# A change to a kernel

A Trainium2 kernel in Tile for eight cores. Each change is traced through the code before it is run; then its result is given, and at the end why.

## The inputs

From the reference program:

~~~python
D_MODEL = 2048
BATCH = 1
SEQ = 1024
DEPTH = 1
ATT_HEADS = 8
ATT_QK_DIM = 64
ATT_V_DIM = 2 * ATT_QK_DIM
D_ATT = ATT_HEADS * ATT_V_DIM
D_ATT_QK = ATT_HEADS * 2 * ATT_QK_DIM
Q_BLOCK = 128
D_SSM = D_MODEL // 2
SSM_GROUP = 16
SSM_GROUPS = D_SSM // SSM_GROUP
SSM_STATE = 64
DT_MIN = 1e-3
DT_MAX = 1e-1
IN_SIZES = (D_ATT_QK, D_ATT_QK, D_ATT, D_ATT, D_SSM, D_SSM, D_MODEL, D_MODEL)
N_IN = sum(IN_SIZES)
RMS_EPS = 1e-6
kernel_name = "hybrid_diffattn_s5_gated_block"
~~~

The reference program's inputs, by name, type and shape, before any split over the cores:

~~~text
x: bfloat16 [1, 1024, 2048]
ln_gain: bfloat16 [1, 2048]
w_in: bfloat16 [1, 2048, 10240]
q_norm_gain: bfloat16 [1, 64]
k_norm_gain: bfloat16 [1, 64]
lambda_q1: bfloat16 [1, 64]
lambda_k1: bfloat16 [1, 64]
lambda_q2: bfloat16 [1, 64]
lambda_k2: bfloat16 [1, 64]
subln_gain: bfloat16 [1, 128]
ssm_lambda_re: bfloat16 [1, 64, 64]
ssm_lambda_im: bfloat16 [1, 64, 64]
ssm_log_dt: bfloat16 [1, 64]
ssm_b_re: bfloat16 [1, 64, 64, 16]
ssm_b_im: bfloat16 [1, 64, 64, 16]
ssm_c_re: bfloat16 [1, 64, 16, 64]
ssm_c_im: bfloat16 [1, 64, 16, 64]
ssm_d: bfloat16 [1, 1024]
w_glu: bfloat16 [1, 1024, 1024]
b_glu: bfloat16 [1, 1024]
w_proj_att: bfloat16 [1, 1024, 2048]
w_proj_ssm: bfloat16 [1, 1024, 2048]
w_out: bfloat16 [1, 2048, 2048]
~~~

## The kernel

This version passes the check below.

~~~python
import math
import concourse.bass as bass
import concourse.tile as tile
from concourse import mybir
from concourse.libnrt import PhysicalAddress, get_dma_mask_from_physical
from concourse.libnrt_rust import logical_to_physical_core_id
from concourse.masks import make_identity
F32 = mybir.dt.float32
BF = mybir.dt.bfloat16
H16 = mybir.dt.float16
AF = mybir.ActivationFunctionType
OP = mybir.AluOpType
AX = mybir.AxisListType
P = 128
GROUPS = [list(range(8))]
EPS = 1e-6
GLU_AT = 8
def input_shard_spec():
    E = ("core_a", "core_b", "hbm")
    return {
        "x": (None, E, None),
        "ssm_lambda_re": (None, E, None),
        "ssm_lambda_im": (None, E, None),
        "ssm_log_dt": (None, E),
        "ssm_b_re": (None, E, None, None),
        "ssm_b_im": (None, E, None, None),
        "ssm_c_re": (None, E, None, None),
        "ssm_c_im": (None, E, None, None),
        "ssm_d": (None, E),
        "w_glu": (None, None, E),
        "b_glu": (None, E),
        "w_proj_att": (None, None, E),
        "w_proj_ssm": (None, None, E),
    }
def kernel(tc, ins, outs):
    nc = tc.nc
    V, S, G, T, SY = nc.vector, nc.scalar, nc.gpsimd, nc.tensor, nc.sync
    x, w_in, w_out = ins["x"], ins["w_in"], ins["w_out"]
    out = outs[0]
    from contextlib import ExitStack
    es = ExitStack()
    with es:
        per = es.enter_context(tc.sbuf_pool(name="per", bufs=1))
        rot = es.enter_context(tc.sbuf_pool(name="rot", bufs=2))
        dram = es.enter_context(tc.tile_pool(name="dram", bufs=1, space=bass.MemoryType.DRAM))
        psum = es.enter_context(tc.psum_pool(name="psum", bufs=2))
        def mm_ps(shape, dt=F32):
            return psum.tile(shape, dt, name="mm", tag="mm")
        def tr_ps(shape, dt, i):
            return psum.tile(shape, dt, name="tr%d" % i, tag="tr%d" % i, bufs=1)
        def s_ps(shape, dt, i):
            return psum.tile(shape, dt, name="s%d" % i, tag="s%d" % i, bufs=1)
        wp = es.enter_context(tc.sbuf_pool(name="wp", bufs=1, side="right"))
        wuz = wp.tile([P, 2, 16, 128], BF, name="wuz", tag="wuz")
        wu, wz = wuz[:, 0], wuz[:, 1]
        wga = wp.tile([P, 16, 256], BF, name="wga", tag="wga")
        wq = wp.tile([P, 16, 512], BF, name="wq", tag="wq")
        wgs = wp.tile([P, 16, 256], BF, name="wgs", tag="wgs")
        xTs = [wp.tile([P, 8, 4, P], H16, name="xT%d" % i, tag="xT%d" % i) for i in range(4)]
        def xm(kt, h):
            return xTs[kt // 4][:, h * 4:(h + 1) * 4, kt % 4, :]
        def xb(kt, b):
            return xTs[kt // 4][:, b, kt % 4, :]
        def load_w(dst, base, width, col=0):
            src = w_in[0, :, bass.ds(pid * width + base, width)].rearrange("(k p) c -> p k c", p=P)
            return SY.dma_start(out=dst[:, :, col:col + width], in_=src)
        def load_wu(half):
            src = w_in[0, half * 1024:(half + 1) * 1024, bass.ds(pid * 128 + 4096, 128)]
            return SY.dma_start(out=wu[:, half * 8:half * 8 + 8, :], in_=src.rearrange("(k p) c -> p k c", p=P))
        def load_wga(q):
            src = w_in[0, q * 512:(q + 1) * 512, bass.ds(pid * 256 + 6144, 256)]
            return SY.dma_start(out=wga[:, q * 4:q * 4 + 4, :], in_=src.rearrange("(k p) c -> p k c", p=P))
        tmp_es = ExitStack()
        sp = tmp_es.enter_context(tc.sbuf_pool(name="sp", bufs=1))
        sp2 = sp
        own = per.tile([P, 4, 2048], BF, name="own", tag="g1")
        xo, sqj = own[:, 0, :], own[:, 3, :]
        ho = own[:, 1, :].bitcast(H16)
        hT = own[:, 2, :].bitcast(H16).rearrange("p (k t) -> p k t", t=P)
        man_es = ExitStack()
        man_es.enter_context(tc.manual_schedule(engines={
            mybir.EngineType.PE, mybir.EngineType.Pool, mybir.EngineType.Activation,
            mybir.EngineType.DVE, mybir.EngineType.SP}))
        for q in range(4):
            SY.dma_start(out=xo[:, q * 512:(q + 1) * 512], in_=x[0, :, q * 512:(q + 1) * 512])
        gain_b = sp.tile([16, P], BF, name="gain_b")
        SY.dma_start(out=gain_b[:], in_=ins["ln_gain"][0].rearrange("(k p) -> k p", p=P))
        pid = SY.partition_id()
        par = sp.tile([P, 2, 4], BF, name="par")
        ldt = sp.tile([P, 4], BF, name="ldt")
        ident = per.tile([P, P], F32, name="ident")
        id_h = per.tile([P, P], H16, name="id_h")
        id_b = per.tile([P, P], BF, name="id_b")
        mhalf = per.tile([P, 4], F32, name="mhalf")
        io9 = sp.tile([P, 9], F32, name="io9")
        io24 = sp.tile([P, 24], F32, name="io24")
        WT = sp.tile([P, 8, 128], BF, name="WT")
        TP = sp.tile([P, 8, 128], BF, name="TP")
        mask = per.tile([P, P], BF, name="mask")
        bri = sp.tile([P, 2, 4, 16], BF, name="bri")
        cnat = sp.tile([P, 2, 2, 64], BF, name="cnat")
        dsk = sp.tile([16, 8, 16], BF, name="dsk")
        lam4 = sp.tile([P, 4, 64], BF, name="lam4")
        qkg_b = per.tile([P, 4], BF, name="qkg_b")
        wglu = per.tile([P, 8, 128], BF, name="wglu")
        load_wu(0)
        load_wga(0)
        def load_att_small():
          for i, n in enumerate(("q_norm_gain", "k_norm_gain")):
            for c in range(2):
                SY.dma_start(out=qkg_b[c * 64:(c + 1) * 64, i:i + 1], in_=ins[n][0].unsqueeze(1))
          SY.dma_start(out=qkg_b[:, 2:3], in_=ins["subln_gain"][0].unsqueeze(1))
          SY.dma_start(out=qkg_b[:, 3:4], in_=ins["b_glu"][0].unsqueeze(1))
          for i, n in enumerate(("lambda_q1", "lambda_k1", "lambda_q2", "lambda_k2")):
            SY.dma_start(out=lam4[:, i, :], in_=ins[n][0].partition_broadcast(P))
        V.memset(mhalf[:], -0.5)
        warm = sp.tile([P, 512], BF, name="warm")
        V.memset(warm[:], 0.0)
        make_identity(nc, ident[:])
        G.tensor_copy(id_b[:], ident[:])
        G.tensor_copy(id_h[:], ident[:])
        G.iota(io9[:], [[1, 9]], base=0, channel_multiplier=0, allow_small_or_imprecise_dtypes=True)
        G.iota(io24[:, 0:16], [[8, 16]], base=0, channel_multiplier=0, allow_small_or_imprecise_dtypes=True)
        G.iota(io24[:, 16:24], [[1, 8]], base=1, channel_multiplier=0, allow_small_or_imprecise_dtypes=True)
        for i, n in enumerate(("ssm_lambda_re", "ssm_lambda_im")):
            G.dma_start(out=par[:, i, :], in_=ins[n][0].rearrange("(j g) p -> (g p) j", g=2))
        for g2 in range(2):
            G.dma_start(
                out=ldt[g2 * 64:(g2 + 1) * 64, :],
                in_=ins["ssm_log_dt"][0].rearrange("(j g) -> g j", g=2)[g2].partition_broadcast(64),
            )
        gain = per.tile([P, 16], F32, name="gain")
        ss4 = per.tile([P, 4], F32, name="ss4")
        rs1 = per.tile([P, 1], F32, name="rs1")
        u_bf = sp.tile([P, 8, 128], BF, name="u_bf", tag="uy")
        S.activation(rs1[:], mhalf[:, 0:1], AF.Sqrt, scale=-1.0)
        def qs(q):
            return slice(q * 512, (q + 1) * 512)
        for q in range(4):
            if q % 2:
                S.activation(sqj[:, qs(q)], xo[:, qs(q)], AF.Square, accum_out=ss4[:, q:q + 1])
            else:
                V.scalar_tensor_tensor(sqj[:, qs(q)], xo[:, qs(q)], 1.0, xo[:, qs(q)], OP.mult, OP.mult,
                                       accum_out=ss4[:, q:q + 1])
        wps_ = mm_ps([P, 512])
        def warm_up(n):
            for _ in range(n):
                T.matmul(wps_[:], warm[:, 0:P], warm[:], start=True, stop=True)
        warm_up(7)
        gps = tr_ps([P, 16], BF, 0)
        T.transpose(gps[:], gain_b[:], id_b[0:16, 0:16])
        warm_up(4)
        V.tensor_reduce(rs1[:], ss4[:], AX.X, OP.add)
        V.tensor_scalar(rs1[:], rs1[:], 1.0 / 2048, EPS, OP.mult, OP.add)
        V.reciprocal(rs1[:], rs1[:])
        S.activation(rs1[:], rs1[:], AF.Sqrt)
        V.tensor_copy(gain[:], gps[:])
        for q in range(4):
            if q % 2:
                S.activation(ho[:, qs(q)], xo[:, qs(q)], AF.Copy, scale=rs1[:, 0:1])
            else:
                V.tensor_scalar(ho[:, qs(q)], xo[:, qs(q)], rs1[:, 0:1], None, OP.mult)
        pcs = [(0, 1), (1, 2), (2, 4), (4, 8), (8, 12), (12, 16)]
        hps = [mm_ps([P, 1, P], H16), mm_ps([P, 1, P], H16), tr_ps([P, 2, P], H16, 1), tr_ps([P, 4, P], H16, 0),
               s_ps([P, 4, P], H16, 0), s_ps([P, 4, P], H16, 1)]
        with tc.collective(replica_groups=GROUPS, shared_outs=[t[:] for t in xTs], sems=6, stream="x") as cc:
            incs, trigs, evs = [], [], []
            def dst(q):
                k0, k1 = pcs[q]
                return xTs[k0 // 4][:, :, k0 % 4:k0 % 4 + k1 - k0, :].rearrange("p r k t -> p r (k t)")
            for q, (k0, k1) in enumerate(pcs):
                for kt in range(k0, k1):
                    T.transpose(hps[q][:, kt - k0, :], ho[:, kt * P:(kt + 1) * P], id_h[:])
                for kt in range(k0, k1):
                    if q % 2:
                        ev = S.activation(hT[:, kt, :], hps[q][:, kt - k0, :], AF.Copy, scale=gain[:, kt:kt + 1])
                    else:
                        ev = V.tensor_scalar(hT[:, kt, :], hps[q][:, kt - k0, :], gain[:, kt:kt + 1], None, OP.mult)
                evs.append(ev)
                incs.append(cc.remote_dma_broadcast_einops(
                    dst(q), hT[:, k0:k1, :].rearrange("p k t -> p (k t)"),
                    remote_sem=cc.sems[q], repeat="R p f -> S p R f"))
                trigs.append(cc.last_trigger)
            for q in range(6):
                cc.wait_inc(cc.sems[q], incs[q], acquire=[dst(q)])
        def after(ins, trigger):
            tc.add_manual_dep(
                ins.ins, trigger.ins.name,
                mybir.DependencyInfo(mybir.DependencyClass.Sync, mybir.DependencyReason.DATA),
                reason="bulk load behind the gather")
            return ins
        after(load_wga(1), evs[2])
        after(load_wu(1), evs[3])
        for q in (2, 3):
            after(load_wga(q), trigs[4])
        for i, n in enumerate(("ssm_b_re", "ssm_b_im")):
            SY.dma_start(out=bri[:, i], in_=ins[n][0].rearrange("(j g) p c -> (g p) j c", g=2))
        for i, n in enumerate(("ssm_c_re", "ssm_c_im")):
            SY.dma_start(out=cnat[:, i], in_=ins[n][0].rearrange("g c p -> (g c) p").unsqueeze(1).to_broadcast([P, 2, 64]))
        SY.dma_start(out=dsk[:], in_=ins["ssm_d"][0].rearrange("(g c) -> g c", g=8).partition_broadcast(16))
        load_w(wz, 5120, 128)
        load_att_small()
        load_w(wq, 0, 128)
        G.memset(TP[:], 0.0)
        G.memset(mask[:], 0.0)
        G.affine_select(mask[:], mask[:], [[-1, P]], OP.is_ge, -1.0e30, base=0, channel_multiplier=1)
        def small(w=1, dt=F32, name="sm"):
            return rot.tile([P, w], dt, name=name, tag=name, bufs=8)
        TAGS = {"w_m": "TB", "ca_m": "TC", "rm": "TA", "rm2": "TB",
                "bt": "TC", "zz": "TA", "ysb": "TA", "gs2": "TB", "rm3": "TC", "rm4": "TB",
                "kern": "uy", "CA": "ca", "X": "cx", "rt": "dec", "dec": "dec"}
        def st(shape, dt=F32, name=None):
            if name in TAGS:
                return sp2.tile(shape, dt, name=name, tag=TAGS[name])
            return sp2.tile(shape, dt, name=name)
        MAGIC = 12582912.0
        C1, C2 = 6.28125, 0.0019350051879882812
        C3 = 2 * math.pi - C1 - C2
        def reduce_angle(t, shape, name):
            k = st(shape, name=name + "_k")
            V.tensor_scalar(k[:], t[:], 1.0 / (2 * math.pi), MAGIC, OP.mult, OP.add)
            V.tensor_scalar(k[:], k[:], -MAGIC, None, OP.add)
            for c in (C1, C2, C3):
                V.scalar_tensor_tensor(t[:], k[:], -c, t[:], OP.mult, OP.add)
            V.tensor_scalar(t[:], t[:], math.pi, -math.pi, OP.min, OP.max)
        lr, li = st([P, 4], name="lr"), st([P, 4], name="li")
        V.tensor_copy(lr[:], par[:, 0])
        V.tensor_copy(li[:], par[:, 1])
        dt_ = st([P, 4], name="dt_")
        S.activation(dt_[:], ldt[:], AF.Exp)
        a = st([P, 4], name="a")
        V.tensor_tensor(a[:], lr[:], dt_[:], OP.mult)
        th = st([P, 4], name="th")
        V.tensor_tensor(th[:], li[:], dt_[:], OP.mult)
        al = st([P, 4, 9], name="al")
        io9b = io9[:].unsqueeze(1).to_broadcast([P, 4, 9])
        V.tensor_tensor(al[:], io9b, a[:].unsqueeze(2).to_broadcast([P, 4, 9]), OP.mult)
        acl = st([P, 4], name="acl")
        V.tensor_scalar(acl[:], a[:], 1.0, -1.0, OP.min, OP.max)
        E9 = st([P, 4, 9], name="E9")
        S.activation(E9[:], al[:], AF.Exp)
        tnh = st([P, 4], name="tnh")
        S.activation(tnh[:], acl[:], AF.Tanh, scale=0.5)
        reduce_angle(th, [P, 4], "th")
        ang = st([P, 2, 4, 9], name="ang")
        V.tensor_tensor(ang[:, 0], io9b, th[:].unsqueeze(2).to_broadcast([P, 4, 9]), OP.mult)
        V.tensor_scalar(ang[:, 1], ang[:, 0], math.pi / 2, None, OP.add)
        reduce_angle(ang, [P, 2, 4, 9], "ang")
        sc9 = st([P, 2, 4, 9], name="sc9")
        shf = st([P, 4], name="shf")
        phi = ang[:, 0, :, 8]
        angc = st([P, 2, 4, 24], name="angc")
        V.tensor_tensor(angc[:, 0], io24[:].unsqueeze(1).to_broadcast([P, 4, 24]),
                        phi.unsqueeze(2).to_broadcast([P, 4, 24]), OP.mult)
        V.tensor_scalar(angc[:, 1], angc[:, 0], math.pi / 2, None, OP.add)
        reduce_angle(angc, [P, 2, 4, 24], "angc")
        scc = st([P, 2, 4, 24], name="scc")
        CT = st([P, 2, 4, 16], name="CT")
        S.activation(scc[:], angc[:], AF.Sin)
        S.activation(sc9[:], ang[:], AF.Sin)
        S.activation(shf[:], th[:], AF.Sin, scale=0.5)
        ups = [mm_ps([P, 512]), mm_ps([P, 512])]
        gas = [s_ps([P, 2, 512], F32, i) for i in range(2)]
        thg = [per.tile([P, 2, 1024], H16, name="thg%d" % gi, tag="tg%d" % gi) for gi in range(2)]
        def acc(ps, w, mcol, h, q, kts=None):
            for kt in kts or range(q * 4, q * 4 + 4):
                T.matmul(ps, w[:, kt, mcol * P:(mcol + 1) * P], xm(kt, h), start=(kt == 0), stop=(kt == 15))
        def acc_u(q, kts=None):
            for h in range(2):
                acc(ups[h][:], wu, 0, h, q, kts)
        def acc_ga(q, kts=None):
            for m_ in range(2):
                for h in range(2):
                    acc(gas[m_][:, h, :], wga, m_, h, q, kts)
        for k0, k1 in pcs[:3]:
            acc_u(0, range(k0, k1))
            acc_ga(0, range(k0, k1))
        acc_ga(1)
        acc_u(1)
        acc_u(2)
        acc_u(3)
        for h in range(2):
            S.activation(u_bf[:, :, h * 64:(h + 1) * 64], ups[h][:].rearrange("p (n t) -> p t n", t=8), AF.Copy)
        ud = dram.tile([8, P, 128], BF, name="ud")
        SY.dma_start(out=ud[:].rearrange("t q n -> q t n"), in_=u_bf[:])
        load_w(wq, 1024, 128, col=128)
        U = sp.tile([P, 8, 128], BF, name="U")
        for t in range(8):
            l = 7 - t
            SY.dma_start(out=U[l * 16:(l + 1) * 16], in_=ud[t].rearrange("(g c) n -> c g n", c=16))
        load_w(wq, 2048, 128, col=256)
        load_w(wq, 3072, 128, col=384)
        rotc = st([P, 2, 4, 128], name="rotc")
        rsh = [P, 4, 16, 8]
        def hi(i):
            return scc[:, i, :, 0:16].unsqueeze(3).to_broadcast(rsh)
        def lo(i):
            return scc[:, i, :, 16:24].unsqueeze(2).to_broadcast(rsh)
        rv = rotc[:].rearrange("p r j (a b) -> p r j a b", b=8)
        rt = st([P, 4, 128], name="rt")
        rt4 = rt[:].rearrange("p j (a b) -> p j a b", b=8)
        G.tensor_tensor(rv[:, 0], hi(0), lo(1), OP.mult)
        G.tensor_tensor(rt4, hi(1), lo(0), OP.mult)
        G.tensor_tensor(rotc[:, 0], rotc[:, 0], rt[:], OP.add)
        G.tensor_tensor(rv[:, 1], hi(1), lo(1), OP.mult)
        G.tensor_tensor(rt4, hi(0), lo(0), OP.mult)
        G.tensor_tensor(rotc[:, 1], rotc[:, 1], rt[:], OP.subtract)
        A9 = st([P, 2, 4, 9], name="A9")
        V.tensor_tensor(A9[:, 0], E9[:], sc9[:, 1], OP.mult)
        V.tensor_tensor(A9[:, 1], E9[:], sc9[:, 0], OP.mult)
        em1 = st([P, 4], name="em1")
        V.tensor_scalar(em1[:], E9[:, :, 1], -1.0, None, OP.add)
        om = st([P, 4], name="om")
        V.tensor_scalar(om[:], tnh[:], -1.0, 1.0, OP.mult, OP.add)
        V.reciprocal(om[:], om[:])
        V.scalar_tensor_tensor(om[:], tnh[:], 2.0, om[:], OP.mult, OP.mult)
        inr = st([P, 4], name="inr")
        V.tensor_tensor(inr[:], acl[:], a[:], OP.is_equal)
        V.tensor_tensor(om[:], om[:], em1[:], OP.subtract)
        V.tensor_tensor(om[:], om[:], inr[:], OP.mult)
        V.tensor_tensor(em1[:], em1[:], om[:], OP.add)
        nr = st([P, 4], name="nr")
        V.tensor_tensor(nr[:], em1[:], sc9[:, 1, :, 1], OP.mult)
        V.tensor_tensor(shf[:], shf[:], shf[:], OP.mult)
        V.scalar_tensor_tensor(nr[:], shf[:], -2.0, nr[:], OP.mult, OP.add)
        ni = A9[:, 1, :, 1]
        den, t4 = st([P, 4], name="den"), st([P, 4], name="t4")
        V.tensor_tensor(den[:], lr[:], lr[:], OP.mult)
        V.tensor_tensor(t4[:], li[:], li[:], OP.mult)
        V.tensor_tensor(den[:], den[:], t4[:], OP.add)
        V.reciprocal(den[:], den[:])
        co = st([P, 2, 4], name="co")
        V.tensor_tensor(co[:, 0], nr[:], lr[:], OP.mult)
        V.tensor_tensor(t4[:], ni, li[:], OP.mult)
        V.tensor_tensor(co[:, 0], co[:, 0], t4[:], OP.add)
        V.tensor_tensor(co[:, 1], ni, lr[:], OP.mult)
        V.tensor_tensor(t4[:], nr[:], li[:], OP.mult)
        V.tensor_tensor(co[:, 1], co[:, 1], t4[:], OP.subtract)
        V.tensor_tensor(co[:, 0], co[:, 0], den[:], OP.mult)
        V.tensor_tensor(co[:, 1], co[:, 1], den[:], OP.mult)
        def cmul(dst, ar, ai, br, bi, shape, nm, neg_im=False, dst2=None):
            m = st([P, 2] + shape, name=nm + "_m")
            V.tensor_tensor(m[:, 0], ar, br, OP.mult)
            V.tensor_tensor(m[:, 1], ai, bi, OP.mult)
            V.tensor_tensor(dst[:, 0], m[:, 0], m[:, 1], OP.subtract)
            V.tensor_tensor(m[:, 0], ar, bi, OP.mult)
            V.tensor_tensor(m[:, 1], ai, br, OP.mult)
            if neg_im:
                V.scalar_tensor_tensor(dst[:, 1], m[:, 0], -1.0, m[:, 1], OP.mult, OP.subtract)
            else:
                V.tensor_tensor(dst[:, 1], m[:, 0], m[:, 1], OP.add)
        def bc_c(ap, n):
            return ap.unsqueeze(2).to_broadcast([P, 4, n])
        Bb = st([P, 2, 4, 16], name="Bb")
        cmul(Bb, bc_c(co[:, 0], 16), bc_c(co[:, 1], 16), bri[:, 0], bri[:, 1], [4, 16], "bb")
        Bbf = st([P, 2, 4, 16], BF, name="Bbf")
        V.tensor_copy(Bbf[:], Bb[:])
        W = st([P, 2, 4, 8, 16], BF, name="W")
        sh8 = [P, 4, 8, 16]
        cmul(W,
             A9[:, 0, :, 0:8].unsqueeze(3).to_broadcast(sh8), A9[:, 1, :, 0:8].unsqueeze(3).to_broadcast(sh8),
             Bb[:, 0].unsqueeze(2).to_broadcast(sh8), Bb[:, 1].unsqueeze(2).to_broadcast(sh8),
             [4, 8, 16], "w")
        def ga_rest(m_):
            for q in range(2, 4):
                for h in range(2):
                    acc(gas[m_][:, h, :], wga, m_, h, q)
            S.activation(thg[0][:, m_, :], gas[m_][:].rearrange("p h t -> p (h t)"), AF.Tanh, scale=0.5)
        ga_rest(0)
        cps = [tr_ps([P, P], BF, i) for i in range(2)]
        for i in range(2):
            T.transpose(cps[i][:], cnat[:, i].rearrange("q d p -> q (d p)"), id_b[:])
        for i in range(2):
            pv = cps[i][:].rearrange("q (j g c) -> q g j c", g=2, c=16)
            for g2 in range(2):
                V.tensor_copy(CT[g2 * 64:(g2 + 1) * 64, i], pv[g2 * 64:(g2 + 1) * 64, g2])
        CA = st([P, 2, 4, 9, 16], BF, name="CA")
        sh9 = [P, 4, 9, 16]
        cmul(CA,
             A9[:, 0].unsqueeze(3).to_broadcast(sh9), A9[:, 1].unsqueeze(3).to_broadcast(sh9),
             CT[:, 0].unsqueeze(2).to_broadcast(sh9), CT[:, 1].unsqueeze(2).to_broadcast(sh9),
             [4, 9, 16], "ca", neg_im=True)
        SL = [slice(g2 * 64, (g2 + 1) * 64) for g2 in range(2)]
        y2 = per.tile([P, 8, 128], BF, name="y2")
        y2s = sp.tile([P, 1024], BF, name="y2s", tag="uy")
        yd = dram.tile([8, P, 128], BF, name="yd")
        ssd = {}
        def ssm_b():
            bre = s_ps([P, 2, 4, 128], F32, 1)
            for ri in range(2):
                for j in range(4):
                    for g2 in range(2):
                        T.matmul(bre[SL[g2], ri, j, :], WT[:, ri * 4 + j, SL[g2]], U[:, 2 * j + g2, :],
                                 start=True, stop=True)
            sn, cs = rotc[:, 0], rotc[:, 1]
            m = st([P, 2, 4, 128], name="rm")
            bt = st([P, 2, 4, 128], name="bt")
            V.tensor_tensor(m[:, 0], bre[:, 0], cs, OP.mult)
            V.tensor_tensor(m[:, 1], bre[:, 1], sn, OP.mult)
            V.tensor_tensor(bt[:, 0], m[:, 0], m[:, 1], OP.add)
            m2 = st([P, 2, 4, 128], name="rm2")
            V.tensor_tensor(m2[:, 0], bre[:, 1], cs, OP.mult)
            V.tensor_tensor(m2[:, 1], bre[:, 0], sn, OP.mult)
            V.tensor_tensor(bt[:, 1], m2[:, 0], m2[:, 1], OP.subtract)
            dec = st([P, 4, 128], name="dec")
            V.tensor_copy(dec[:], E9[:, :, 8].unsqueeze(2).to_broadcast([P, 4, 128]))
            V.memset(dec[:, :, 0:1], 0.0)
            z = st([P, 2, 4, 128], name="zz")
            for ri in range(2):
                V.tensor_tensor_scan(z[:, ri].rearrange("p j n -> p (j n)"), dec[:].rearrange("p j n -> p (j n)"),
                                     bt[:, ri].rearrange("p j n -> p (j n)"), 0.0, OP.mult, OP.add)
            m3 = st([P, 2, 4, 128], name="rm3")
            m4 = st([P, 2, 4, 128], name="rm4")
            X = st([P, 2, 4, 128], BF, name="X")
            V.memset(X[:, :, :, 0:1], 0.0)
            V.tensor_tensor(m3[:, 0], z[:, 0], cs, OP.mult)
            V.tensor_tensor(m3[:, 1], z[:, 1], sn, OP.mult)
            V.tensor_tensor(X[:, 0, :, 1:128], m3[:, 0, :, 0:127], m3[:, 1, :, 0:127], OP.subtract)
            G.tensor_tensor(m4[:, 0], z[:, 0], sn, OP.mult)
            G.tensor_tensor(m4[:, 1], z[:, 1], cs, OP.mult)
            G.tensor_tensor(X[:, 1, :, 1:128], m4[:, 0, :, 0:127], m4[:, 1, :, 0:127], OP.add)
            ssd["X"] = X
        def ssm_y():
            X = ssd["X"]
            yps = s_ps([P, 8, 128], F32, 0)
            for j in range(4):
                for g2 in range(2):
                    T.matmul(yps[:, g2 * 4 + j, :], TP[:, g2 * 4 + j, :], U[:, 2 * j + g2, :], start=True, stop=False,
                             skip_group_check=True)
                for ri in range(2):
                    for g2 in range(2):
                        T.matmul(yps[:, g2 * 4 + j, :], CA[SL[g2], ri, j, 1:9, :].rearrange("p l c -> p (l c)"),
                                 X[SL[g2], ri, j, :], start=False, stop=(ri == 1), skip_group_check=True)
            ysb = st([P, 1024], name="ysb")
            for g2 in range(2):
                S.copy(ysb[:].rearrange("p (j g n) -> p g j n", g=2, j=4)[:, g2], yps[:, g2 * 4:g2 * 4 + 4, :])
            yf = ysb[:]
            s2 = st([P, 1024], name="gs2")
            for hh in range(2):
                cs_ = slice(hh * 512, (hh + 1) * 512)
                S.activation(s2[:, cs_], yf[:, cs_], AF.Square)
                V.tensor_scalar(s2[:, cs_], s2[:, cs_], 0.044715, 1.0, OP.mult, OP.add)
                V.tensor_tensor(s2[:, cs_], s2[:, cs_], yf[:, cs_], OP.mult)
                S.activation(s2[:, cs_], s2[:, cs_], AF.Tanh, scale=math.sqrt(2.0 / math.pi))
                V.scalar_tensor_tensor(y2s[:, cs_], s2[:, cs_], 1.0, yf[:, cs_], OP.add, OP.mult)
            for t in range(8):
                SY.dma_start(out=yd[t].rearrange("(g c) n -> c g n", c=16),
                             in_=y2s[t * 16:(t + 1) * 16, :].rearrange("c (g n) -> c g n", g=8))
            SY.dma_start(out=y2[:], in_=yd[:].rearrange("t q n -> q t n"))
        zps = []
        def do_z(h):
            ps = tr_ps([P, 512], F32, 1 - h)
            for q in range(4):
                acc(ps[:], wz, 0, h, q)
            zps.append(ps)
        ga_rest(1)
        ps = tr_ps([P, 8, P], BF, 0)
        for ri in range(2):
            for j in range(4):
                T.transpose(ps[:, ri * 4 + j, :], W[:, ri, j].rearrange("q l c -> q (l c)"), id_b[:])
        V.tensor_copy(WT[:], ps[:])
        kps = s_ps([16, 8, 128], F32, 0)
        for j in range(4):
            for ri in range(2):
                for g2 in range(2):
                    T.matmul(kps[:, g2 * 4 + j, :], Bbf[SL[g2], ri, j, :],
                             CA[SL[g2], ri, j, 0:8, :].rearrange("p l c -> p (l c)"),
                             start=(ri == 0), stop=(ri == 1), skip_group_check=True)
        dd = st([16, 8, 16], name="dd")
        V.tensor_tensor(dd[:].rearrange("p (g j) c -> p g j c", g=2), dsk[:].rearrange("p (j g) c -> p g j c", g=2),
                        ident[0:16, 0:16].unsqueeze(1).unsqueeze(1).to_broadcast([16, 2, 4, 16]), OP.mult)
        kern = st([16, 8, 128], BF, name="kern")
        V.tensor_copy(kern[:, :, 16:128], kps[:, :, 16:128])
        V.tensor_tensor(kern[:, :, 0:16], kps[:, :, 0:16], dd[:], OP.add)
        for l in range(8):
            ti = 7 - l
            SY.dma_start(
                out=TP[l * 16:(l + 1) * 16, :, ti * 16:128], in_=kern[:, :, 0:(8 - ti) * 16])
        load_w(wgs, 8192, 256)
        SY.dma_start(out=wglu[:], in_=ins["w_glu"][0].rearrange("(r p) c -> p r c", p=P))
        lpr = sp.tile([P, 2, 64], F32, name="lpr")
        V.tensor_tensor(lpr[:], lam4[:, 0:4:2, :], lam4[:, 1:4:2, :], OP.mult)
        lsum = sp.tile([P, 2], F32, name="lsum")
        V.tensor_reduce(lsum[:], lpr[:], AX.X, OP.add)
        lex = sp.tile([P, 2], F32, name="lex")
        S.activation(lex[:], lsum[:], AF.Exp)
        nlam = per.tile([P, 1], F32, name="nlam")
        V.scalar_tensor_tensor(nlam[:], lex[:, 1:2], -0.2, lex[:, 0:1], OP.add, OP.subtract)
        qkg = per.tile([P, 4], F32, name="qkg")
        V.tensor_scalar(qkg[:, 0:1], qkg_b[:, 0:1], 0.125, None, OP.mult)
        V.tensor_copy(qkg[:, 1:2], qkg_b[:, 1:2])
        V.tensor_scalar(qkg[:, 2:3], qkg_b[:, 2:3], 0.4, None, OP.mult)
        V.tensor_scalar(qkg[:, 3:4], qkg_b[:, 3:4], 0.5, None, OP.mult)
        do_z(0)
        ssm_b()
        do_z(1)
        szs = per.tile([P, 1024], BF, name="szs")
        for h in range(2):
            tz = rot.tile([P, 512], F32, name="tz2", tag="tzs")
            S.activation(tz[:], zps[h][:], AF.Tanh, scale=0.5)
            V.scalar_tensor_tensor(szs[:, h * 512:(h + 1) * 512], tz[:], 1.0, zps[h][:], OP.add, OP.mult)
        man_es.close()
        pe_es = ExitStack()
        pe_es.enter_context(tc.manual_schedule(engines={mybir.EngineType.PE, mybir.EngineType.Pool}))
        qT = per.tile([P, 1024], H16, name="qT")
        kT = per.tile([P, 1024], H16, name="kT")
        vsb = per.tile([P, 8, P], BF, name="vsb")
        sza = per.tile([P, 8, P], BF, name="sza")
        yattT = per.tile([P, 1024], BF, name="yattT")
        qps, qks = {}, {}
        def q_mm(b, half):
            if half == 0:
                qps[b] = mm_ps([P, 512])
            ps = qps[b]
            for kt in range(half * 8, half * 8 + 8):
                T.matmul(ps[:], xb(kt, b), wq[:, kt, :], start=(kt == 0), stop=(kt == 15))
        qrs = {}
        def q_ev1(b):
            ps = qps[b]
            sq = rot.tile([P, 256], F32, name="sq", tag="sq")
            S.activation(sq[:], ps[:, 0:256], AF.Square)
            ss = small(4, name="qss")
            V.tensor_reduce(ss[:], sq[:].rearrange("p (a d) -> p a d", d=64), AX.X, OP.add)
            ms = small(4, name="qms")
            V.tensor_scalar(ms[:], ss[:], 1.0 / 64, EPS, OP.mult, OP.add)
            qrs[b] = rs = small(4, name="qrs")
            G.tensor_tensor(rs[:], ms[:], mhalf[:, 0:4], OP.pow)
        def q_ev2(b):
            ps = qps[b]
            S.copy(vsb[:, b, :], ps[:, 256:384])
            tz = rot.tile([P, P], F32, name="tz", tag="tz")
            S.activation(tz[:], ps[:, 384:512], AF.Tanh, scale=0.5)
            qk = qks[b] = rot.tile([P, 256], H16, name="qk", tag="qk")
            V.tensor_tensor(qk[:].rearrange("p (a d) -> p a d", d=64),
                            ps[:, 0:256].rearrange("p (a d) -> p a d", d=64),
                            qrs[b][:].unsqueeze(2).to_broadcast([P, 4, 64]), OP.mult)
            V.scalar_tensor_tensor(sza[:, b, :], tz[:], 1.0, ps[:, 384:512], OP.add, OP.mult)
        def k_tr(b):
            tp = tr_ps([P, 2, P], H16, 0)
            qk = qks[b]
            T.transpose(tp[:, 0, :], qk[:, 0:128], id_h[:])
            T.transpose(tp[:, 1, :], qk[:, 128:256], id_h[:])
            S.activation(qT[:, b * P:(b + 1) * P], tp[:, 0, :], AF.Copy, scale=qkg[:, 0:1])
            if b == 0:
                S.activation(kT[:, 0:P], tp[:, 1, :], AF.Copy, scale=qkg[:, 1:2])
                return
            V.tensor_scalar(kT[:, b * P:(b + 1) * P], tp[:, 1, :], qkg[:, 1:2], None, OP.mult)
        att = {}
        def a_qk(i):
            nk = (i + 1) * P
            dc = i * P // 512
            spss = []
            for c in range(2):
                sps = s_ps([P, 1024], F32, c)
                T.matmul(sps[:, i * P:(i + 1) * P], id_b[:], mask[:], start=True, stop=False, skip_group_check=True)
                spss.append(sps)
            for n0 in range(0, nk, 512):
                n1 = min(n0 + 512, nk)
                for c in range(2):
                    sl = slice(c * 64, (c + 1) * 64)
                    T.matmul(spss[c][:, n0:n1], qT[sl, i * P:(i + 1) * P], kT[sl, n0:n1],
                             start=(n0 // 512 != dc), stop=True, skip_group_check=True)
            nms = []
            for c in range(2):
                nm = small(1, name="nm")
                V.tensor_reduce(nm[:], spss[c][:, 0:nk], AX.X, OP.max, negate=True)
                nms.append(nm)
            att[i] = (spss, nms)
        def a_exp(i):
            nk = (i + 1) * P
            spss, nms = att[i]
            pr, ls = [], []
            for c in range(2):
                p_ = rot.tile([P, 1024], BF, name="p%d" % c, tag="p%d" % c)
                l_ = small(1, name="l%d" % c)
                S.activation(p_[:, 0:nk], spss[c][:, 0:nk], AF.Exp, bias=nms[c][:, 0:1], accum_out=l_[:])
                pr.append(p_)
                ls.append(l_)
            att[i] = (pr, ls)
        def a_cc(i):
            pr, ls = att[i]
            r1 = small(1, name="r1")
            V.reciprocal(r1[:], ls[1][:])
            cc = small(1, name="cc")
            V.scalar_tensor_tensor(cc[:], r1[:], nlam[:, 0:1], ls[0][:], OP.mult, OP.mult)
            e2 = small(1, name="e2")
            V.scalar_tensor_tensor(e2[:], ls[0][:], EPS, ls[0][:], OP.mult, OP.mult)
            att[i] = (pr, cc, e2)
        def a_wd(i):
            nk = (i + 1) * P
            pr, cc, e2 = att[i]
            wd = pr[0]
            V.scalar_tensor_tensor(wd[:, 0:nk], pr[1][:, 0:nk], cc[:, 0:1], pr[0][:, 0:nk], OP.mult, OP.add)
            att[i] = (wd, e2)
        def b_tr(i):
            wd, e2 = att[i]
            wt_ps = tr_ps([P, 8, P], BF, 0)
            for kb in range(i + 1):
                T.transpose(wt_ps[:, kb, :], wd[:, kb * P:(kb + 1) * P], id_b[:])
            wT = rot.tile([P, 8, P], BF, name="wT", tag="wT")
            S.copy(wT[:, 0:i + 1, :], wt_ps[:, 0:i + 1, :])
            att[i] = (wT, e2)
        def c_pv(i):
            wT, e2 = att[i]
            o = tr_ps([P, P], F32, 1)
            for kb in range(i + 1):
                T.matmul(o[:], wT[:, kb, :], vsb[:, kb, :], start=(kb == 0), stop=(kb == i))
            sq = rot.tile([P, P], F32, name="osq", tag="osq")
            ss = small(1, name="oss")
            S.activation(sq[:], o[:], AF.Square, accum_out=ss[:])
            att[i] = (o, ss, e2)
        def c_ms(i):
            o, ss, e2 = att[i]
            ms = small(1, name="oms")
            V.scalar_tensor_tensor(ms[:], ss[:], 1.0 / 128, e2[:], OP.mult, OP.add)
            rs = small(1, name="ors")
            G.tensor_tensor(rs[:], ms[:], mhalf[:, 0:1], OP.pow)
            att[i] = (o, rs)
        def c_ya(i):
            o, rs = att[i]
            y = rot.tile([P, P], BF, name="ya", tag="ya")
            V.scalar_tensor_tensor(y[:], o[:], rs[:, 0:1], sza[:, i, :], OP.mult, OP.mult)
            att[i] = y
        def d_tr(i):
            yt = tr_ps([P, P], BF, 1)
            T.transpose(yt[:], att[i][:], id_b[:])
            V.tensor_scalar(yattT[:, i * P:(i + 1) * P], yt[:], qkg[:, 2:3], None, OP.mult)
        def gather(dst, src, stream, pat="R p f -> S p R f", rearr=None):
            with tc.collective(replica_groups=GROUPS, shared_outs=[dst], sems=1, stream=stream) as cc:
                (recv,) = cc.sems
                kw = {"repeat": pat} if rearr is None else {"rearrange": rearr}
                inc = cc.remote_dma_broadcast_einops(dst, src, remote_sem=recv, **kw)
                cc.wait_inc(recv, inc, acquire=[dst])
                return cc.last_trigger
        def do_glu():
            y2f = y2[:].rearrange("q t n -> q (t n)")
            for h in range(2):
                ps = mm_ps([P, 512])
                for r in range(8):
                    T.matmul(ps[:], wglu[:, r, :], yg[:, r, h * 512:(h + 1) * 512], start=(r == 0), stop=(r == 7))
                tg = rot.tile([P, 512], F32, name="tg", tag="tzs")
                S.activation(tg[:], ps[:], AF.Tanh, bias=qkg[:, 3:4], scale=0.25)
                V.scalar_tensor_tensor(tg[:], tg[:], 1.0, y2f[:, h * 512:(h + 1) * 512], OP.add, OP.mult)
                V.tensor_tensor(
                    yss[:].rearrange("p (n t) -> p t n", t=8)[:, h * 4:(h + 1) * 4, :],
                    tg[:].rearrange("p (t n) -> p t n", t=4),
                    szs[:].rearrange("p (n t) -> p t n", t=8)[:, h * 4:(h + 1) * 4, :], OP.mult)
            yssg = per.tile([P, 8, 1024], BF, name="yssg", tag="g0")
            return yssg
        gps_ = {}
        def gate(m_, h, part):
            if part == 0:
                gps_[0] = mm_ps([P, 512])
            ps = gps_[0]
            for q in (part * 2, part * 2 + 1):
                acc(ps[:], wgs, m_, h, q)
            if part == 1:
                S.activation(thg[1][:, m_, h * 512:(h + 1) * 512], ps[:], AF.Tanh, scale=0.5)
        wo = {}
        wov = w_out[0].rearrange("(r m p) c -> m p r c", m=2, p=P)
        def load_wo(pool, i, n, tag):
            t = pool.tile([P, n, 2, 2048], BF, name="wo%d" % i, tag=tag)
            loads = []
            for k in range(n):
                m_, rh = (i + k) // 4, (i + k) % 4
                loads.append(SY.dma_start(out=t[:, k], in_=wov[m_, :, rh * 2:(rh + 1) * 2, :]))
                for r in range(2):
                    wo[(m_, rh * 2 + r)] = t[:, k, r, :]
            return loads
        fill = [(m_, h) for m_ in range(2) for h in range(2)]
        def dense(k, part):
            if k < 8:
                q_mm(k, part)
            else:
                gate(*fill[k - 8], part)
        yg = per.tile([P, 8, 1024], BF, name="yg", tag="g0")
        loop_es = ExitStack()
        for k in range(12):
            if k == 2:
                loop_es.enter_context(tc.manual_schedule(engines={
                    mybir.EngineType.PE, mybir.EngineType.Pool, mybir.EngineType.DVE, mybir.EngineType.Activation}))
            iq, ia, ib, ic, idd = k, k - 2, k - 3, k - 3, k - 4
            dense(k, 0)
            if k == 1:
                ssm_y()
            if 0 <= ia < 8:
                a_qk(ia)
            if 0 <= ib < 7:
                b_tr(ib)
            if 0 <= idd < 6:
                d_tr(idd)
            if 0 <= ia < 8:
                a_exp(ia)
            if k == 11:
                c_pv(7)
                c_ms(7)
                c_ya(7)
            if k == GLU_AT + 1:
                gather(yssg[:], yss[:], "ssm")
            dense(k, 1)
            if idd == 6:
                d_tr(6)
            if iq < 8:
                q_ev1(iq)
            if 0 <= ia < 8:
                a_cc(ia)
            if 0 <= ic < 7:
                c_pv(ic)
            if 0 <= k - 1 < 8:
                k_tr(k - 1)
            if 0 <= ic < 7:
                c_ms(ic)
            if 0 <= ia < 8:
                a_wd(ia)
            if iq < 8:
                q_ev2(iq)
            if 0 <= ic < 7:
                c_ya(ic)
            if k == 10:
                b_tr(7)
            if k == 0:
                load_wo(wp, 0, 1, "wuz")
                load_wo(wp, 1, 1, "wga")
            if k == 5:
                trig = gather(yg[:], y2[:].rearrange("q t n -> q (t n)"), "ssm")
                tmp_es.close()
                late = es.enter_context(tc.sbuf_pool(name="late", bufs=1, reuse_waits="tile"))
                wpa = late.tile([P, 8, 256], BF, name="wpa")
                after(SY.dma_start(out=wpa[:], in_=ins["w_proj_att"][0].rearrange("(r p) c -> p r c", p=P)), trig)
                wps = late.tile([P, 8, 256], BF, name="wps")
                after(SY.dma_start(out=wps[:], in_=ins["w_proj_ssm"][0].rearrange("(r p) c -> p r c", p=P)), trig)
                yss = late.tile([P, 1024], BF, name="yss")
                for ld in load_wo(late, 4, 2, "wo45"):
                    after(ld, trig)
                xres = late.tile([P, 2048], BF, name="xres")
                after(SY.dma_start(out=xres[:], in_=x[0]), trig)
            if k == GLU_AT:
                load_wo(wp, 2, 2, "wq")
                yssg = do_glu()
        load_wo(wp, 6, 1, "xT0")
        m2a = late.tile([P, 2, 2, 512], F32, name="m2a")
        def p_ssm(m_, h):
            hs = slice(h * 512, (h + 1) * 512)
            pb = mm_ps([P, 512])
            for r in range(8):
                T.matmul(pb[:], wps[:, r, m_ * P:(m_ + 1) * P], yssg[:, r, hs], start=(r == 0), stop=(r == 7))
            V.scalar_tensor_tensor(m2a[:, m_, h, :], thg[1][:, m_, hs], 1.0, pb[:], OP.add, OP.mult)
        d_tr(7)
        yattg = per.tile([P, 8, 1024], BF, name="yattg", tag="g1")
        trig = gather(yattg[:], yattT[:], "att")
        for ld in load_wo(wp, 7, 1, "xT1"):
            after(ld, trig)
        ogs = [wp.tile([P, 8, 512], BF, name="og%d" % i, tag=t) for i, t in enumerate(("xT2", "xT3", "wgs"))]
        for og in ogs:
            G.memset(og[:].bitcast(F32), 0.0)
        p_ssm(0, 0)
        p_ssm(0, 1)
        p_ssm(1, 0)
        p_ssm(1, 1)
        mgs = []
        for m_ in range(2):
            mrg = late.tile([P, 1024], BF, name="mrg%d" % m_)
            for h in range(2):
                hs = slice(h * 512, (h + 1) * 512)
                for cs in ([hs] if not (m_ == 1 and h == 1) else [slice(512, 768), slice(768, 1024)]):
                    n_ = cs.stop - cs.start
                    pa = mm_ps([P, n_])
                    for r in range(8):
                        T.matmul(pa[:], wpa[:, r, m_ * P:(m_ + 1) * P], yattg[:, r, cs], start=(r == 0), stop=(r == 7))
                    m1 = rot.tile([P, n_], F32, name="m1", tag="tzs")
                    V.scalar_tensor_tensor(m1[:], thg[0][:, m_, cs], 1.0, pa[:], OP.add, OP.mult)
                    V.scalar_tensor_tensor(mrg[:, cs], m2a[:, m_, h, cs.start - h * 512:cs.stop - h * 512], 0.125,
                                           m1[:], OP.mult, OP.add)
            mg = late.tile([P, 8, P], BF, name="mg%d" % m_)
            gather(mg[:], mrg[:].rearrange("p (s t) -> p s t", s=8), "mrg", rearr="R p S t -> S p R t")
            mgs.append(mg)
        ogs.append(per.tile([P, 8, 512], BF, name="og3", tag="g0"))
        G.memset(ogs[3][:].bitcast(F32), 0.0)
        cols = [(0, 256), (256, 512), (512, 768), (768, 1024), (1024, 1280), (1280, 1536), (1536, 1792), (1792, 2048)]
        NC = len(cols)
        def halves(og):
            return [og[:].rearrange("p r (i c) -> p i r c", i=2)[:, i] for i in range(2)]
        ogv = halves(ogs[0]) + halves(ogs[1]) + halves(ogs[2]) + halves(ogs[3])
        ops_ = {}
        def o_mm(ms, n):
            c0, c1 = cols[n]
            if ms == 0:
                ops_[n] = (mm_ps([P, c1 - c0]) if n // 2 == 2 else
                           (s_ps, tr_ps, None, s_ps)[n // 2]([P, c1 - c0], F32, n % 2))[:]
            for r in range(8):
                T.matmul(ops_[n], mgs[ms][:, r, :], wo[(ms, r)][:, c0:c1],
                         start=(ms == 0 and r == 0), stop=(ms == 1 and r == 7))
        def o_ev(n):
            c0, c1 = cols[n]
            V.scalar_tensor_tensor(ogv[n][:, 0, :], ops_[n], 0.5, xres[:, c0:c1], OP.mult, OP.add)
        for n in range(4):
            o_mm(0, n)
        for n in range(4):
            o_mm(1, n)
            o_ev(n)
        for n in range(4, NC):
            o_mm(0, n)
            o_mm(1, n)
            o_ev(n)
        loop_es.close()
        pe_es.close()
        with tc.collective(replica_groups=GROUPS, shared_outs=[og[:, 1:8, :] for og in ogv], sems=NC, stream="out") as cc:
            for arm in tc.SwitchCoreId([mybir.EngineType.Pool]):
                rank = arm.logical % 8
                node = arm.node_id_4
                phys = [logical_to_physical_core_id(arm.logical - rank + q, node, trn_type="TRN2") for q in range(8)]
                masks = [get_dma_mask_from_physical(p, phys[0]) for p in phys]
                dst = PhysicalAddress.from_phys(phys[0], node_id=node)
                if rank:
                    for n in range(NC):
                        cc.remote_dma(ogv[n][:, rank, :], ogv[n][:, 0, :], remote_sem=cc.sems[n], pid=dst.pnc,
                                      routing_id=arm.pa.rid, dma_engine_mask=masks[rank])
                else:
                    cc.wait_entry_barrier(synchronizes=[])
                    for n in range(NC):
                        cc.wait_inc(cc.sems[n], sum(bin(m).count("1") for m in masks[1:]),
                                    acquire=[ogv[n][:, 1:8, :]])
        with tc.If(pid == 0):
            for n in range(NC):
                SY.dma_start(out=out[0].rearrange("(r p) c -> p r c", p=P)[:, :, cols[n][0]:cols[n][1]],
                             in_=ogv[n])
~~~

## The check

Each version is built for the chip and then run in the instruction-level simulator with its race detector on. The run must end, and the outputs must be finite and agree with the reference within bounds. A version can fail by a data race, a semaphore race, a deadlock, NaN or inf, wrong values, a read of memory that it has not written, or a refusal by the build. The simulator fills memory that was never written with NaN and refuses most reads of bytes that still belong to an earlier tile. Tile gives a tile its slot at its first write; tiles of one tag take their slots in the order in which the code first writes them, while other ready work may be reordered; a deadlock over slots is found when the kernel is built.

## Change 1, to the kernel above

~~~diff
--- before.py
+++ after.py
@@ -92,7 +92,7 @@
         id_h = per.tile([P, P], H16, name="id_h")
         id_b = per.tile([P, P], BF, name="id_b")
         mhalf = per.tile([P, 4], F32, name="mhalf")
-        io9 = sp.tile([P, 9], F32, name="io9")
+        io9 = sp.tile([P, 17], F32, name="io9")
         io24 = sp.tile([P, 24], F32, name="io24")
         WT = sp.tile([P, 8, 128], BF, name="WT")
         TP = sp.tile([P, 8, 128], BF, name="TP")
@@ -108,18 +108,19 @@
         def load_att_small():
           for i, n in enumerate(("q_norm_gain", "k_norm_gain")):
             for c in range(2):
-                SY.dma_start(out=qkg_b[c * 64:(c + 1) * 64, i:i + 1], in_=ins[n][0].unsqueeze(1))
-          SY.dma_start(out=qkg_b[:, 2:3], in_=ins["subln_gain"][0].unsqueeze(1))
-          SY.dma_start(out=qkg_b[:, 3:4], in_=ins["b_glu"][0].unsqueeze(1))
+                G.dma_start(out=qkg_b[c * 64:(c + 1) * 64, i:i + 1], in_=ins[n][0].unsqueeze(1))
+          G.dma_start(out=qkg_b[:, 2:3], in_=ins["subln_gain"][0].unsqueeze(1))
+          G.dma_start(out=qkg_b[:, 3:4], in_=ins["b_glu"][0].unsqueeze(1))
           for i, n in enumerate(("lambda_q1", "lambda_k1", "lambda_q2", "lambda_k2")):
-            SY.dma_start(out=lam4[:, i, :], in_=ins[n][0].partition_broadcast(P))
+            G.dma_start(out=lam4[:, i, :], in_=ins[n][0].partition_broadcast(P))
         V.memset(mhalf[:], -0.5)
         warm = sp.tile([P, 512], BF, name="warm")
         V.memset(warm[:], 0.0)
         make_identity(nc, ident[:])
         G.tensor_copy(id_b[:], ident[:])
         G.tensor_copy(id_h[:], ident[:])
-        G.iota(io9[:], [[1, 9]], base=0, channel_multiplier=0, allow_small_or_imprecise_dtypes=True)
+        G.iota(io9[:, 0:9], [[1, 9]], base=0, channel_multiplier=0, allow_small_or_imprecise_dtypes=True)
+        G.iota(io9[:, 9:17], [[-1, 8]], base=7, channel_multiplier=0, allow_small_or_imprecise_dtypes=True)
         G.iota(io24[:, 0:16], [[8, 16]], base=0, channel_multiplier=0, allow_small_or_imprecise_dtypes=True)
         G.iota(io24[:, 16:24], [[1, 8]], base=1, channel_multiplier=0, allow_small_or_imprecise_dtypes=True)
         for i, n in enumerate(("ssm_lambda_re", "ssm_lambda_im")):
@@ -199,7 +200,6 @@
             SY.dma_start(out=cnat[:, i], in_=ins[n][0].rearrange("g c p -> (g c) p").unsqueeze(1).to_broadcast([P, 2, 64]))
         SY.dma_start(out=dsk[:], in_=ins["ssm_d"][0].rearrange("(g c) -> g c", g=8).partition_broadcast(16))
         load_w(wz, 5120, 128)
-        load_att_small()
         load_w(wq, 0, 128)
         G.memset(TP[:], 0.0)
         G.memset(mask[:], 0.0)
@@ -232,21 +232,21 @@
         V.tensor_tensor(a[:], lr[:], dt_[:], OP.mult)
         th = st([P, 4], name="th")
         V.tensor_tensor(th[:], li[:], dt_[:], OP.mult)
-        al = st([P, 4, 9], name="al")
-        io9b = io9[:].unsqueeze(1).to_broadcast([P, 4, 9])
-        V.tensor_tensor(al[:], io9b, a[:].unsqueeze(2).to_broadcast([P, 4, 9]), OP.mult)
+        al = st([P, 4, 17], name="al")
+        io9b = io9[:].unsqueeze(1).to_broadcast([P, 4, 17])
+        V.tensor_tensor(al[:], io9b, a[:].unsqueeze(2).to_broadcast([P, 4, 17]), OP.mult)
         acl = st([P, 4], name="acl")
         V.tensor_scalar(acl[:], a[:], 1.0, -1.0, OP.min, OP.max)
-        E9 = st([P, 4, 9], name="E9")
+        E9 = st([P, 4, 17], name="E9")
         S.activation(E9[:], al[:], AF.Exp)
         tnh = st([P, 4], name="tnh")
         S.activation(tnh[:], acl[:], AF.Tanh, scale=0.5)
         reduce_angle(th, [P, 4], "th")
-        ang = st([P, 2, 4, 9], name="ang")
-        V.tensor_tensor(ang[:, 0], io9b, th[:].unsqueeze(2).to_broadcast([P, 4, 9]), OP.mult)
+        ang = st([P, 2, 4, 17], name="ang")
+        V.tensor_tensor(ang[:, 0], io9b, th[:].unsqueeze(2).to_broadcast([P, 4, 17]), OP.mult)
         V.tensor_scalar(ang[:, 1], ang[:, 0], math.pi / 2, None, OP.add)
-        reduce_angle(ang, [P, 2, 4, 9], "ang")
-        sc9 = st([P, 2, 4, 9], name="sc9")
+        reduce_angle(ang, [P, 2, 4, 17], "ang")
+        sc9 = st([P, 2, 4, 17], name="sc9")
         shf = st([P, 4], name="shf")
         phi = ang[:, 0, :, 8]
         angc = st([P, 2, 4, 24], name="angc")
@@ -267,7 +267,9 @@
                 T.matmul(ps, w[:, kt, mcol * P:(mcol + 1) * P], xm(kt, h), start=(kt == 0), stop=(kt == 15))
         def acc_u(q, kts=None):
             for h in range(2):
-                acc(ups[h][:], wu, 0, h, q, kts)
+                for kt in kts or range(q * 4, q * 4 + 4):
+                    T.matmul(ups[h][:], wu[:, kt, :].rearrange("p (g c) -> p c g", g=8), xm(kt, h),
+                             start=(kt == 0), stop=(kt == 15))
         def acc_ga(q, kts=None):
             for m_ in range(2):
                 for h in range(2):
@@ -285,9 +287,8 @@
         SY.dma_start(out=ud[:].rearrange("t q n -> q t n"), in_=u_bf[:])
         load_w(wq, 1024, 128, col=128)
         U = sp.tile([P, 8, 128], BF, name="U")
-        for t in range(8):
-            l = 7 - t
-            SY.dma_start(out=U[l * 16:(l + 1) * 16], in_=ud[t].rearrange("(g c) n -> c g n", c=16))
+        SY.dma_start(out=U[:].rearrange("p g n -> p (g n)"),
+                     in_=ud[:].rearrange("t (c g) n -> (t c) (g n)", g=8))
         load_w(wq, 2048, 128, col=256)
         load_w(wq, 3072, 128, col=384)
         rotc = st([P, 2, 4, 128], name="rotc")
@@ -305,7 +306,8 @@
         G.tensor_tensor(rv[:, 1], hi(1), lo(1), OP.mult)
         G.tensor_tensor(rt4, hi(0), lo(0), OP.mult)
         G.tensor_tensor(rotc[:, 1], rotc[:, 1], rt[:], OP.subtract)
-        A9 = st([P, 2, 4, 9], name="A9")
+        load_att_small()
+        A9 = st([P, 2, 4, 17], name="A9")
         V.tensor_tensor(A9[:, 0], E9[:], sc9[:, 1], OP.mult)
         V.tensor_tensor(A9[:, 1], E9[:], sc9[:, 0], OP.mult)
         em1 = st([P, 4], name="em1")
@@ -358,7 +360,7 @@
         W = st([P, 2, 4, 8, 16], BF, name="W")
         sh8 = [P, 4, 8, 16]
         cmul(W,
-             A9[:, 0, :, 0:8].unsqueeze(3).to_broadcast(sh8), A9[:, 1, :, 0:8].unsqueeze(3).to_broadcast(sh8),
+             A9[:, 0, :, 9:17].unsqueeze(3).to_broadcast(sh8), A9[:, 1, :, 9:17].unsqueeze(3).to_broadcast(sh8),
              Bb[:, 0].unsqueeze(2).to_broadcast(sh8), Bb[:, 1].unsqueeze(2).to_broadcast(sh8),
              [4, 8, 16], "w")
         def ga_rest(m_):
@@ -377,7 +379,7 @@
         CA = st([P, 2, 4, 9, 16], BF, name="CA")
         sh9 = [P, 4, 9, 16]
         cmul(CA,
-             A9[:, 0].unsqueeze(3).to_broadcast(sh9), A9[:, 1].unsqueeze(3).to_broadcast(sh9),
+             A9[:, 0, :, 0:9].unsqueeze(3).to_broadcast(sh9), A9[:, 1, :, 0:9].unsqueeze(3).to_broadcast(sh9),
              CT[:, 0].unsqueeze(2).to_broadcast(sh9), CT[:, 1].unsqueeze(2).to_broadcast(sh9),
              [4, 9, 16], "ca", neg_im=True)
         SL = [slice(g2 * 64, (g2 + 1) * 64) for g2 in range(2)]
@@ -472,10 +474,8 @@
         kern = st([16, 8, 128], BF, name="kern")
         V.tensor_copy(kern[:, :, 16:128], kps[:, :, 16:128])
         V.tensor_tensor(kern[:, :, 0:16], kps[:, :, 0:16], dd[:], OP.add)
-        for l in range(8):
-            ti = 7 - l
-            SY.dma_start(
-                out=TP[l * 16:(l + 1) * 16, :, ti * 16:128], in_=kern[:, :, 0:(8 - ti) * 16])
+        for t in range(8):
+            SY.dma_start(out=TP[t * 16:(t + 1) * 16, :, t * 16:128], in_=kern[:, :, 0:(8 - t) * 16])
         load_w(wgs, 8192, 256)
         SY.dma_start(out=wglu[:], in_=ins["w_glu"][0].rearrange("(r p) c -> p r c", p=P))
         lpr = sp.tile([P, 2, 64], F32, name="lpr")
~~~

### Trace

1. The hunks, in order.
- `io9` grows from 9 to 17 fp32 columns (pool `sp`).
- `load_att_small` issues its DMAs from `G` instead of `SY`; they write `qkg_b` and `lam4`.
- `io9` is filled by two iotas, 0:9 and 9:17.
- The call `load_att_small()` leaves its place before `load_w(wq, 0, 128)`.
- `al`, `E9`, `ang`, `ang_k` and `sc9` go to 17 columns.
- `acc_u` takes its stationary operand as `wu[:, kt, :].rearrange("p (g c) -> p c g", g=8)`; it writes `ups`.
- `U` is loaded by one DMA from `ud` instead of eight.
- `load_att_small()` is called after the last `rotc` op; `A9` goes to 17 columns.
- `W` reads `A9[..., 9:17]`, and `CA` reads `A9[..., 0:9]`.
- The `TP` loads use row block t instead of 7-t.

2. Column 9+i of `io9`. `G.iota(io9[:, 9:17], [[-1, 8]], base=7, ...)` gives 7 at column 9, 4 at column 12 and 0 at column 16. The first iota gives 0..8 in columns 0..8. Together they cover all 17 columns before `al` reads `io9b`. The source is `Pool` and the reader is `V`; both accesses are of a Tile tile, so the semaphore is generated. The values are small integers and exact in fp32.

3. Do the fixed indices still mean the same thing? `phi = ang[:, 0, :, 8]` is still power 8. `E9[:, :, 8]` in `dec`, `E9[:, :, 1]` in `em1`, `sc9[:, 1, :, 1]` and `A9[:, 1, :, 1]` all lie in columns 0..8, which are unchanged. Every whole-tile op has matching widths: `V.tensor_tensor(A9[:, 0], E9[:], sc9[:, 1], OP.mult)` is [P,4,17] throughout, and `reduce_angle(ang, [P, 2, 4, 17], "ang")` creates `ang_k` in the same shape. `S.activation(sc9[:], ang[:], AF.Sin)` matches. `CA` would break with 17 columns against `sh9`, but it is sliced to `0:9`.

4. The order of u's channels. The original stationary column q = g*16+c became partition q of `ups`. The new operand walks c outer (step 1, count 16) and g inner (step 16, count 8), so output partition q' = c*8+g holds channel g*16+c. Partition 0 is (c0,g0), partition 1 is (c0,g1), i.e. column 16, partition 65 is (c8,g1), i.e. column 24, and partition 127 is column 127. All 128 columns appear once.

5. Is that operand legal? It has 128 rows in dim 0 with a row step, and two free dims in one partition. The SBUF page of the Trainium skill says that a compute operand is a start address with step/count pairs in a 4-D layout, with later dims as element steps along the partition; steps 1 and 16 fit that. No fp32 is involved (`wu` is BF against the H16 moving operand, as before). Whether the builder wants a flat stationary operand is not printed. `xm(kt, h)`, the moving operand, already has two free dims against a flat `ups[h][:]`, which shows flattening on that side only. A small risk stays.

6. Accumulation. `acc_u(0, range(0,1))` starts at kt=0 and later calls go on to `acc_u(3)`, kt=15, with `start=(kt == 0), stop=(kt == 15)`, as `acc` did. The h loop is outside, each `ups[h]` is a bank of its own, and `acc_ga` writes `gas`, which are other banks. The group structure is unchanged.

7. The path to `U`. `u_bf[q', t, n]` goes to `ud[t, q', n]`. The new read is `ud[:].rearrange("t (c g) n -> (t c) (g n)", g=8)`. In elements t steps 16384, c steps 8*128 = 1024, g steps 128 and n steps 1. Since 16*1024 = 16384, (t c) merges into 128 rows of 1024, and (g n) into 1024 contiguous elements. So `U[t*16+c, g, n]` holds channel g*16+c at time t. The SBUF side has 128 partitions in dim 0 and 1024 contiguous elements. It covers all of `U`. The store to `ud` and this load sit on the same queue, which does not order them: the DMA page says to wait on the first DMA's completion. `ud` is a tile of a Tile pool, so that wait comes from its tracking.

8. Does time in partition order agree with the consumers? Before, row block l held t = 7-l. Now row block l holds t = l. The consumers of `U` are `bre` (with `WT`) and `yps` (with `TP`).
- `WT`: W's block l used power l = 7-t. Now block l uses column 9+l, power 7-l = 7-t. At l=0 the power is 7, at l=3 it is 4, at l=7 it is 0. The transposes `W[:, ri, j].rearrange("q l c -> q (l c)")` put block l at partitions l*16.., the same as `U`. It agrees.
- `TP`: before, l held t = ti = 7-l with columns from ti*16 and kernel lags 0..7-ti. Now row block t has columns t*16:128 from `kern[:, :, 0:(8 - t) * 16]`. At t=0 that is 128 columns, at t=4 64 against 64, at t=7 columns 112:128 from 16. Lag equals output time minus t. The rest is zero from `G.memset(TP[:], 0.0)`.

9. Does anything else read the permuted u? `u_bf` is read only by the store to `ud`. The skip term is inside `kern` through `dd`, indexed by c and group; `U` still has c on partitions and g on the free axis, and `U[:, 2 * j + g2, :]` selects the group as before. The y side, `yd` with `"(g c) n -> c g n"`, is untouched, and `wz` keeps the flat order through `acc`, so `szs` and `y2` still match.

10. The moved small loads. `lam4` is first read by `V.tensor_tensor(lpr[:], lam4[:, 0:4:2, :], ...)`, and `qkg_b` by `V.tensor_scalar(qkg[:, 0:1], qkg_b[:, 0:1], ...)`; both are traced after the new call, so the dependencies are seen. Column coverage: i=0,1 with c=0,1 fill columns 0 and 1 of all 128 partitions, then columns 2 and 3. `lam4` gets four broadcasts.

11. Can `Pool` stall for ever there? It first runs six `rotc` ops, which need `scc` from `S.activation(scc[:], angc[:], AF.Sin)`; that chain needs `par`, `ldt` and `V`, none of them behind this point on `Pool`. The moved DMAs write fresh tiles, each under its own tag, so they wait on no release. `Pool`'s next work is in `ssm_b`. The x collective is earlier in program order. No cycle forms. A plain or broadcast DMA from `Pool` is legal by the DMA page, and the same engine already loads `ldt` by `partition_broadcast`. The fragments are small (64 or 128 rows each), far from a descriptor limit. None of these casts.

12. Space. Growth in `sp`: `io9` +32, `al` and `E9` +128 each, `ang`, `ang_k`, `sc9`, `A9` +256 each, about 1.3 KiB. A rough total while `sp` is open: `wp` 73728, `per` about 58900, `rot` about 25100, `sp` about 43700 before the change, near 201400 of about 212992 bytes. About 10 KiB remains. `late` opens after `tmp_es.close()` and is unchanged.

13. Slots under tag `uy`: `u_bf`, `kern`, `y2s` in that order, as before. `kern` waits for the `ud` store; `y2s` waits for the eight `TP` loads, still eight. The removed seven `U` DMAs carry no hand-written semaphore.

14. Weighing. The reversal of time is carried through all three places, `U`, `W` and `TP`, and the channel permutation is undone by the `(c g)` split. No fault was found. The riskiest new access is the two-dim stationary operand in `acc_u`; for its data, the line `ud[:].rearrange("t (c g) n -> (t c) (g n)", g=8)` closes it, and for legality the operand layout supports it, with the builder's own check unseen. The forecast is a pass.

Verdict before the run: it passes the check (chance of passing: 88 in 100).

### Result

The version was refused by the build.

~~~text
AssertionError: matmul: the stationary operand (lhsT) lowers to [[4096, 128], [1, 16], [16, 8]], which must be a [K, M] pattern with exactly one free dimension (got 3 dims including the partition dim); slice or rearrange lhsT so its free dims merge (the compiler back end: "RHS AP can only have one free dimension")
~~~

## Trying a fix

The message refuses a stationary operand with two free dims. Its pattern is the one that `acc_u` passes: `wu` is half of `wuz`, whose row is 2*16*128 = 4096 elements, hence [4096, 128]; the rearrange "p (g c) -> p c g" gives c as [1, 16] and g as [16, 8]. Since 16 steps of 1 do not reach 16, and g is inner, the two never merge. The changed matmul line in `acc_u` set it off. A repair can hand over 128 columns already in (c g) order, since the single load of `U` relies on that order. Permuting the store to `ud` would need several DMAs. A copy of `wu` in that order keeps one store and one load. Other stationary operands, such as those from `TP`, `WT` and `CA`, have one free dim.

~~~diff
--- before.py
+++ after.py
@@ -224,4 +224,10 @@
                 V.scalar_tensor_tensor(t[:], k[:], -c, t[:], OP.mult, OP.add)
             V.tensor_scalar(t[:], t[:], math.pi, -math.pi, OP.min, OP.max)
+        wup = sp.tile([P, 16, 128], BF, name="wup", tag="TA")
+        def permute_wu(half):
+            ks = slice(half * 8, half * 8 + 8)
+            V.tensor_copy(wup[:, ks, :].rearrange("p k (c g) -> p k c g", g=8),
+                          wu[:, ks, :].rearrange("p k (g c) -> p k c g", g=8))
+        permute_wu(0)
         lr, li = st([P, 4], name="lr"), st([P, 4], name="li")
         V.tensor_copy(lr[:], par[:, 0])
@@ -260,4 +266,5 @@
         S.activation(sc9[:], ang[:], AF.Sin)
         S.activation(shf[:], th[:], AF.Sin, scale=0.5)
+        permute_wu(1)
         ups = [mm_ps([P, 512]), mm_ps([P, 512])]
         gas = [s_ps([P, 2, 512], F32, i) for i in range(2)]
@@ -269,5 +276,5 @@
             for h in range(2):
                 for kt in kts or range(q * 4, q * 4 + 4):
-                    T.matmul(ups[h][:], wu[:, kt, :].rearrange("p (g c) -> p c g", g=8), xm(kt, h),
+                    T.matmul(ups[h][:], wup[:, kt, :], xm(kt, h),
                              start=(kt == 0), stop=(kt == 15))
         def acc_ga(q, kts=None):
~~~

`wup[:, kt, :]` is 128 contiguous columns, so one free dim. Tag `TA` is 4096 bytes for `rm` as for `wup`, so no space is added, and `rm` is first written in `ssm_b`, after the last `acc_u` matmul, without a cycle. The copies wait only for the two `wu` loads, which wait for nothing later on `V`. The risk left is a fault in the later changed DMAs, which the refusal hid; the trace's arithmetic for them holds. Chance of passing: 88 in 100.

The patched version passed the check.

The run confirms that `wup[:, kt, :]` is accepted and that the new order of channels and time gives right values; it was not run on a chip. The patch cures the fault. It gives up `acc_u` starting straight from `wu`: its matmuls now wait for two `V` copies. Eight stores to `ud`, one per g, could put the channels in (c g) order instead; that version was not run. "16 steps of 1 do not reach 16" is false: they do; merging needs an outer step of 128.

## Why change 1 failed

The rule that decides the case is the builder's, and it comes from the message: a stationary operand is a [K, M] pattern with exactly one free dimension. Two free dims merge only where the outer step equals the inner step times the inner count, here 16*8 = 128, and the outer step is 1. What protected the lines before the change was `w[:, kt, mcol * P:(mcol + 1) * P]`, a single free run of 128 elements.

The trace in hindsight. Step 5 met the deciding operand and let it through. It took the general four-dim layout from the SBUF page as covering a stationary operand, and it set the moving operand `xm(kt, h)` beside it, although it noted that this shows flattening on that side only. It did not test whether c and g merge. The printed code gave a hint: other stationary operands, such as `CA[SL[g2], ri, j, 1:9, :].rearrange("p l c -> p (l c)")` or `WT[:, ri * 4 + j, SL[g2]]`, reduce to one free dim. That is a pattern, not the rule; the rule itself appears only in the message. Step 14 repeated that the layout supports legality.

Step 7's address arithmetic and step 8's time reversal hold on recount, and the patched version, which keeps both, passes with them. No second fault showed.

To carry over. When a change rearranges a matmul's stationary operand, write out its step/count pairs and check that the free dims merge into one; a general operand layout of several dims, or a moving operand with two free dims, does not license the same for lhsT.
